# A change to a kernel

A Trainium2 kernel in Tile for eight cores. Each change is traced through the code before it is run; then its result is given, and at the end why.

## The inputs

From the reference program:

~~~python
D_MODEL = 1024
BATCH = 1
SEQ = 512
DEPTH = 2
HEAD_DIM = 64
ROPE_DIMS = HEAD_DIM // 4
ROPE_THETA = 500000.0
Q_BLOCK = 128
CONV_W = 3
CONV_WIDTH = 512
DIFF_HEADS = 4
DIFF_V_DIM = 2 * HEAD_DIM
NSA_HEADS = 8
NSA_GROUPS = 2
NSA_HPG = NSA_HEADS // NSA_GROUPS
CMP_BLOCK = 32
CMP_STRIDE = 16
SEL_BLOCK = 64
SEL_TOPK = 16
N_LOCAL_SEL = 2
WINDOW = 512
PHI_HIDDEN = 128
BRANCH_WIDTH = 512
N_BRANCHES = 3
D_FF = 2816
ALPHA = (2 * DEPTH) ** 0.25
BETA = (8 * DEPTH) ** -0.25
LN_EPS = 1e-5
NEG = -1e30
BIG = 1e30
COL_SIZES = (CONV_WIDTH, CONV_WIDTH, CONV_WIDTH,
             DIFF_HEADS * 2 * HEAD_DIM, DIFF_HEADS * 2 * HEAD_DIM, DIFF_HEADS * DIFF_V_DIM,
             NSA_HEADS * HEAD_DIM, 6 * NSA_GROUPS * HEAD_DIM, N_BRANCHES * NSA_HEADS,
             N_BRANCHES * D_MODEL)
D_IN = sum(COL_SIZES)
SPLIT_POINTS = tuple(int(c) for c in np.cumsum(COL_SIZES)[:-1])
kernel_name = 'hybrid_conv_diffattn_nsa_trunk'
_drawn_inputs = setup_float32
def setup_float32(seed: int = 0) -> dict:
    key = jax.random.key(0)
    k = jax.random.split(key, 20)
    def nrm(kk, shape, scale):
        return jax.random.normal(kk, shape, jnp.float32) * scale
    return {
        'x': nrm(k[0], (BATCH, SEQ, D_MODEL), 1.0),
        'w_in': nrm(k[1], (DEPTH, D_MODEL, D_IN), D_MODEL ** -0.5),
        'conv_a_w': nrm(k[2], (DEPTH, CONV_W, CONV_WIDTH), CONV_W ** -0.5),
        'diff_lambda': nrm(k[3], (DEPTH, 4, HEAD_DIM), 0.1),
        'diff_subln': 1.0 + nrm(k[4], (DEPTH, DIFF_V_DIM), 0.02),
        'nsa_cmp_pos': nrm(k[5], (DEPTH, 2, CMP_BLOCK, HEAD_DIM), 0.1),
        'nsa_phi_w1': nrm(k[6], (DEPTH, 2, CMP_BLOCK * HEAD_DIM, PHI_HIDDEN), (CMP_BLOCK * HEAD_DIM) ** -0.5),
        'nsa_phi_w2': nrm(k[7], (DEPTH, 2, PHI_HIDDEN, HEAD_DIM), PHI_HIDDEN ** -0.5),
        'w_branch': nrm(k[8], (DEPTH, N_BRANCHES, BRANCH_WIDTH, D_MODEL), BRANCH_WIDTH ** -0.5),
        'w_o': nrm(k[9], (DEPTH, D_MODEL, D_MODEL), BETA * D_MODEL ** -0.5),
        'ln1_g': 1.0 + nrm(k[10], (DEPTH, D_MODEL), 0.02),
        'ln1_b': nrm(k[11], (DEPTH, D_MODEL), 0.02),
        'ffn_w_up': nrm(k[12], (DEPTH, D_MODEL, 2 * D_FF), D_MODEL ** -0.5),
        'ffn_conv_w': nrm(k[13], (DEPTH, CONV_W, 2 * D_FF), CONV_W ** -0.5),
        'ffn_conv_b': nrm(k[14], (DEPTH, 2 * D_FF), 0.02),
        'ffn_w_down': nrm(k[15], (DEPTH, D_FF, D_MODEL), BETA * D_FF ** -0.5),
        'ln2_g': 1.0 + nrm(k[16], (DEPTH, D_MODEL), 0.02),
        'ln2_b': nrm(k[17], (DEPTH, D_MODEL), 0.02),
    }
def setup_float32(seed=0):
    import zlib
    import numpy as np
    out = dict(_drawn_inputs(seed))
    spreads = {}
    factors = {'diff_lambda': 6.817, 'diff_subln': 8.0, 'nsa_cmp_pos': 8.0, 'ffn_conv_b': 5.922}
    for name, (base, spread) in spreads.items():
        noise = np.random.default_rng([zlib.crc32(name.encode()), seed]).standard_normal(out[name].shape)
        drawn = base * np.exp(spread * noise) if base else spread * noise
        out[name] = __import__('jax').numpy.asarray(drawn.astype(out[name].dtype))
    for name, factor in factors.items():
        out[name] = (out[name] * factor).astype(out[name].dtype)
    return out
def setup_inputs():
    return {k: jnp.asarray(v).astype(jnp.bfloat16) for k, v in setup_float32(0).items()}
~~~

## The kernel

This version passes the check below. Parts that the changes do not touch are left out, as marked.

~~~python
import math
import ml_dtypes
import numpy as np
import concourse.bass as bass
from concourse import mybir
AF = mybir.ActivationFunctionType
ALU = mybir.AluOpType
AX = mybir.AxisListType
BF = mybir.dt.bfloat16
F32 = mybir.dt.float32
S = 512
D = 1024
DEPTH = 2
DFF = 2816
FC = DFF // 8
ALPHA = (2 * DEPTH) ** 0.25
EPS = 1e-5
NEGM = -1e30
NCMP = 31
ZC = 1027
ALL8 = ("core_a", "core_b", "hbm")
DBG = None
def input_shard_spec():
    return {
        "conv_a_w": (None, None, ALL8),
        "w_branch": (None, None, None, ALL8),
        "w_o": (None, None, ALL8),
        "ffn_w_down": (None, ALL8, None),
    }
# ... lines 30 to 62 left out
def kernel(tc, ins, outs):
    nc = tc.nc
    out = outs[0]
    V, A, P, T = nc.vector, nc.scalar, nc.gpsimd, nc.tensor
# ... lines 67 to 76 left out
    NTB, NTP, NTF = tb.shape[1], tp.shape[2], tf.shape[1]
    def dbg(name, ap):
        if DBG is not None:
            DBG(nc, name, ap)
    from contextlib import ExitStack
    with ExitStack() as es:
# ... lines 83 to 88 left out
        def MM():
            return pmm.tile([128, 512], F32, tag="mm", name="mm")
        TT = MM
        cb = cpool.tile([128, NTB], BF, name="cb")
        xt = one.tile([128, 4, D], BF, tag="xt", name="xt")
# ... lines 94 to 97 left out
        cp = cpool.tile([128, NTP], BF, name="cp")
        cf = cpool.tile([128, NTF], F32, name="cf")
# ... lines 100 to 107 left out
        nhalf = cpool.tile([128, 2], F32, name="nhalf")
        V.memset(nhalf[:], -0.5)
        yR = [xpool.tile([128, 8, 384], BF, name=f"yR{h}") for h in range(2)]
        mR = [xpool.tile([128, 8, 256], BF, name=f"mR{h}") for h in range(2)]
        gR = [[xpool.tile([128, 8, 256], BF, name=f"gR{n}{h}") for h in range(2)] for n in range(2)]
        sR = [[xpool.tile([128, 8, 4], F32, name=f"sR{n}{h}") for h in range(2)] for n in range(2)]
        dR = [xpool.tile([128, 8, 256], BF, name=f"dR{h}") for h in range(2)]
        shared = [t[:] for grpt in (yR, mR, dR, *gR, *sR) for t in grpt]
        cc = es.enter_context(tc.collective(replica_groups=[list(range(8))], shared_outs=shared, sems=28))
        semi = [0]
        w_in = ins["w_in"]
        def seg(l, off, wd):
            return w_in[l][:, bass.ds(off, wd)].rearrange("(k p) c -> p k c", p=128)
        def loads(l, s, which, gated):
            def go(dst, src):
                if gated:
                    z = dst
                    while len(z.shape) > 2:
                        z = z[:, 0]
                    V.memset(z[0:1, 0:1], 0.0)
                nc.sync.dma_start(out=dst, in_=src)
            if "wt" in which:
                s.wt = wpool.tile([128, 8, ZC], BF, tag="wt", name=f"wt{l}")
# ... lines 131 to 145 left out
                ]:
                    go(s.wt[:, :, c : c + wd], seg(l, off, wd))
                    yield
            if "w1" in which:
                s.w1 = wpool.tile([128, 32, 128], BF, tag="w1", name=f"w1_{l}")
                s.w2 = wpool.tile([128, 2, 64], BF, tag="w2", name=f"w2_{l}")
                for kv in range(2):
                    w1s = ins["nsa_phi_w1"][l, kv].rearrange("(j d) h -> d j h", d=64)
                    for j in range(0, 32, 16):
                        go(s.w1[64 * kv : 64 * kv + 64, j : j + 16], w1s[:, j : j + 16])
                        yield
                go(s.w2[:], ins["nsa_phi_w2"][l].rearrange("v h d -> h v d"))
                yield
            if "wg" in which:
                s.wg = wpool.tile([128, 8, 384], BF, tag="wg", name=f"wg{l}")
                for b in range(3):
                    go(s.wg[:, :, 128 * b : 128 * b + 128], seg(l, pid * 128 + (4376 + 1024 * b), 128))
                    yield
            if "br" in which:
                wac = wpool.tile([128, 8, 128], BF, tag="wac", name=f"wac{l}")
                wb = wpool.tile([128, 4, 128], BF, tag="wb", name=f"wb{l}")
                wo = wpool.tile([128, 8, 128], BF, tag="wo", name=f"wo{l}")
                s.br = wac, wb, wo
                w = ins["w_branch"]
                go(wac[0:64], w[l, 0].rearrange("(r p) c -> p r c", p=64))
# ... lines 171 to 176 left out
            if "ffn" in which:
                wu = wpool.tile([128, 8, 768], BF, tag="wu", name=f"wu{l}")
                wd_ = wpool.tile([128, 3, D], BF, tag="wd", name=f"wd{l}")
                s.ffn = wu, wd_
                up = ins["ffn_w_up"][l]
                V.memset(wu[:, :, 384 + FC : 768], 0.0)
# ... lines 183 to 197 left out
        L = [St() for _ in range(DEPTH)]
        for _ in loads(0, L[0], ("wt", "w1", "wg", "br", "ffn"), False):
            pass
        mpar = cp[:, 0:256]
# ... lines 202 to 207 left out
        r1 = one.tile([1, 2 * 192], BF, name="r1")
        P.dma_start(out=r1[:], in_=ins["conv_a_w"].rearrange("l j c -> (l j c)").rearrange("(a f) -> a f", a=1))
        posr = one.tile([32, 2, 2, 64], BF, name="posr")
        P.dma_start(out=posr[:], in_=ins["nsa_cmp_pos"].rearrange("l v j d -> j l v d"))
        lr = one.tile([1, 2, 4, 64], BF, name="lr")
        P.dma_start(out=lr[:], in_=ins["diff_lambda"].rearrange("(a l) v d -> a l v d", a=1))
        rows = one.tile([128, 128], BF, name="rows")
# ... lines 215 to 219 left out
        rows2 = one.tile([8, 2, FC], BF, name="rows2")
# ... lines 221 to 227 left out
        xo = one.tile([128, 4, 128], BF, name="xo")
# ... lines 229 to 231 left out
        gbo = [cpool.tile([2, 2, 128], BF, name=f"gbo{n}") for n in range(2)]
# ... lines 233 to 238 left out
        gbf = cpool.tile([2, D], BF, name="gbf")
# ... lines 240 to 249 left out
        prm = cpool.tile([128, 128], F32, name="prm")
        fpr = cpool.tile([128, 6, 8], F32, name="fpr")
        gbT = cpool.tile([128, 2, 2, 8, 2], BF, name="gbT")
        caw = cpool.tile([128, 2, 3, 64], BF, name="caw")
        nlam = cpool.tile([128, 2], F32, name="nlam")
        slg = cpool.tile([128, 2], F32, name="slg")
        posT = cpool.tile([128, 2, 32], BF, name="posT")
        diag = [cpool.tile([128, 6, 3, 128], BF, name=f"dg{l}") for l in range(2)]
        def own(ln, gb, l):
            i = 64 + 2 * (2 * ln + gb) + l
            return prm[:, i : i + 1]
        def fconv(l, au, j, t):
            i = 3 * l + j if j < 3 else 6 + l
            return fpr[:, 3 * au + t, i : i + 1]
        nl = one.tile([1, 2], F32, name="nl")
        def params0():
            lp = one.tile([1, 2, 2, 64], F32, name="lp")
            lr4 = lr[:].rearrange("a l (v w) d -> a l v w d", w=2)
            V.tensor_tensor(lp[:], lr4[:, :, :, 0, :], lr4[:, :, :, 1, :], ALU.mult)
            ls = one.tile([1, 2, 2], F32, name="ls")
            V.tensor_reduce(ls[:], lp[:], AX.X, ALU.add)
            A.activation(ls[:], ls[:], AF.Exp)
            V.tensor_tensor(nl[:], ls[:, :, 1], ls[:, :, 0], ALU.subtract)
            for l in range(2):
                li = 0.8 - 0.6 * math.exp(-0.3 * l)
                V.tensor_scalar(nl[:, l : l + 1], nl[:, l : l + 1], -li, None, ALU.add)
        def params1():
            pt = TT()
            T.matmul(pt[:, 0:384], ones_b[0:1, :], r1[:], start=True, stop=True)
            T.matmul(pt[:, 384:386], ones_f[0:1, :], nl[:], start=True, stop=True)
            for l in range(2):
                T.matmul(pt[:, 400 + 32 * l : 432 + 32 * l], posr[:, l].rearrange("j v d -> j (v d)"), ident[0:32, 0:32], start=True, stop=True)
            V.tensor_copy(caw[:], pt[:, 0:384].rearrange("p (l j c) -> p l j c", l=2, j=3))
            V.tensor_copy(nlam[:], pt[:, 384:386])
            V.tensor_copy(posT[:], pt[:, 400:464].rearrange("p (l j) -> p l j", l=2))
        def params2():
            pt = TT()
            T.matmul(pt[:, 0:128], rows[:], ident, start=True, stop=True)
            for au in range(2):
                for t in range(3):
                    n = 128 if t < 2 else 96
                    i = 128 + 8 * (3 * au + t)
                    T.matmul(pt[0:n, i : i + 8], rows2[:, au, 128 * t : 128 * t + n], ident[0:8, 0:8], start=True, stop=True)
            V.memset(fpr[:], 0.0)
            V.tensor_copy(prm[:], pt[:, 0:128])
            for au in range(2):
                V.tensor_copy(fpr[:, 3 * au : 3 * au + 2], pt[:, 128 + 24 * au : 144 + 24 * au].rearrange("p (t i) -> p t i", t=2))
                V.tensor_copy(fpr[0:96, 3 * au + 2], pt[0:96, 144 + 24 * au : 152 + 24 * au])
            for ln in range(2):
                for g in range(2):
                    V.tensor_scalar(
                        gbT[:, ln, :, :, g], prm[:, 32 * ln + 16 * g : 32 * ln + 16 * g + 16].rearrange("p (l k) -> p l k", l=2),
                        2.0 * g - 1.0, None, ALU.mult,
                    )
            for l in range(2):
                li = 0.8 - 0.6 * math.exp(-0.3 * l)
                V.tensor_scalar(slg[:, l : l + 1], prm[:, 72 + l : 73 + l], 1.0 - li, None, ALU.mult)
        def make_diag(l):
            for t in range(6):
                for j in range(3):
                    if j == 1:
                        V.tensor_scalar(diag[l][:, t, j, :], ident, fconv(l, t // 3, j, t % 3), None, ALU.mult)
                    else:
                        A.activation(diag[l][:, t, j, :], ident, AF.Copy, scale=fconv(l, t // 3, j, t % 3))
                yield
        def bcast(dst, src, pattern=None, a2a=False):
            sem = cc.sems[semi[0]]
            semi[0] += 1
            if a2a:
                cc.remote_dma_broadcast_einops(dst, src, remote_sem=sem, rearrange="R p S f -> S p R f")
            else:
                cc.remote_dma_broadcast_einops(dst, src, remote_sem=sem, repeat="R p f -> S p R f")
            cc.wait_inc(sem, 16, acquire=[dst])
        class Norm:
            def __init__(self, l, n, h, col=True):
                self.col = col
                st = work.tile([128, 2, 2], F32, tag="st", name="st")
                V.tensor_reduce(st[:].rearrange("p b s -> p (b s)"), sR[n][h][:].rearrange("p r s -> p s r"), AX.X, ALU.add)
                m2 = work.tile([128, 2], F32, tag="m2", name="m2")
                V.tensor_tensor(m2[:], st[:, :, 0], st[:, :, 0], ALU.mult)
                ve = work.tile([128, 2], F32, tag="ve", name="ve")
                V.scalar_tensor_tensor(ve[:], st[:, :, 1], EPS, m2[:], ALU.add, ALU.subtract)
                self.rstd = work.tile([128, 2], F32, tag="rstd", name="rstd", bufs=4)
                P.tensor_tensor(self.rstd[:], ve[:], nhalf[:, 0:2], ALU.pow)
                self.nsb = work.tile([128, 2, 3], BF, tag="nsb", name="nsb", bufs=4)
                V.tensor_copy(self.nsb[:, :, 0], st[:, :, 0])
                V.tensor_tensor(self.nsb[:, :, 1], ve[:], self.rstd[:], ALU.mult)
                V.tensor_copy(self.nsb[:, :, 2], self.rstd[:])
            def fin(self):
                nsb = self.nsb
                pt = TT()
                for b in range(2):
                    T.matmul(pt[0:2, 256 + 128 * b : 384 + 128 * b], nsb[:, b, 0:2], ident, start=True, stop=True)
                if self.col:
                    for b in range(2):
                        T.matmul(
                            pt[:, 128 * b : 128 * b + 128], nsb[:, b, 2:3].broadcast_to([128, 128]), ident,
                            start=True, stop=True,
                        )
                self.rows = work.tile([2, 256], BF, tag="lnr", name="lnr", bufs=4)
                V.tensor_copy(self.rows[:], pt[0:2, 256:512])
                if self.col:
                    self.bc = work.tile([128, 256], F32, tag="lbc", name="lbc", bufs=4)
                    A.copy(self.bc[:], pt[:, 0:256])
        def gw(dst, w, ln, l, ncol):
            nt = (ncol + 127) // 128
            nf = ncol // 128
            pt = MM()
            gc = one.tile([128, 9, 2], BF, tag="gc", name="gc")
            for c in range(nt):
                n = min(128, ncol - 128 * c)
                for k in range(8):
                    T.matmul(pt[0:n, 2 * c : 2 * c + 2], w[:, k, 128 * c : 128 * c + n], gbT[:, ln, l, k, :], start=(k == 0), stop=(k == 7))
            V.tensor_copy(gc[:, 0:nf], pt[:, 0 : 2 * nf].rearrange("p (c g) -> p c g", g=2))
            if nt > nf:
                n = ncol - 128 * nf
                V.tensor_copy(gc[0:n, nf], pt[0:n, 2 * nf : 2 * nf + 2])
            yield
            for c0 in range(0, nt, 4):
                pt = MM()
                c1 = min(c0 + 4, nt)
                for c in range(c0, c1):
                    n = min(128, ncol - 128 * c)
                    T.matmul(pt[0:2, 128 * (c - c0) : 128 * (c - c0) + n], gc[0:n, c, :], ident[0:n, 0:n], start=True, stop=True)
                m = min(ncol, 128 * c1) - 128 * c0
                V.tensor_copy(dst[:, 128 * c0 : 128 * c0 + m], pt[0:2, 0:m])
            yield
        def resid_send(l, n, h, ps, scale, xa_ap):
            r = work.tile([128, 256], BF, tag="r", name="r")
            V.scalar_tensor_tensor(r[:], ps, scale, xa_ap, ALU.mult, ALU.add)
            rg = work.tile([128, 256], BF, tag="rg", name="rg", bufs=4)
            V.tensor_scalar(rg[:], r[:], own(n, 0, l), None, ALU.mult)
            bcast(gR[n][h][:], rg[:])
            sq = work.tile([128, 256], BF, tag="sq", name="sq")
            A.activation(sq[:], r[:], AF.Square)
            def send():
                pt = TT()
                for b in range(2):
                    T.matmul(pt[:, 2 * b : 2 * b + 1], r[:, 128 * b : 128 * b + 128], ones_b[:, 0:1], start=True, stop=True)
                    T.matmul(pt[:, 2 * b + 1 : 2 * b + 2], sq[:, 128 * b : 128 * b + 128], ones_b[:, 0:1], start=True, stop=True)
                ss = work.tile([128, 4], F32, tag="ss4", name="ss4", bufs=4)
                V.tensor_scalar(ss[:], pt[:, 0:4], 1.0 / D, None, ALU.mult)
                bcast(sR[n][h][:], ss[:])
            return rg, send
        evi = [0]
        def evac(dst, src, sc=None):
            evi[0] += 1
            if evi[0] % 2:
                if sc is None:
                    V.tensor_copy(dst, src)
                else:
                    V.tensor_scalar(dst, src, sc, None, ALU.mult)
            else:
                A.activation(dst, src, AF.Copy, scale=1.0 if sc is None else sc)
        def layer_tiles(l):
            s = L[l]
            s.zq = one.tile([128, 4, 640], BF, tag="zq", name="zq")
            s.vsw = one.tile([128, 4, 2, 65], BF, tag="vsw", name="vsw")
            s.vd = one.tile([128, 4, 129], BF, tag="vd", name="vd")
            s.zc = one.tile([128, 4, 195], BF, tag="zc", name="zc")
            P.memset(s.vsw[:, :, :, 64:65], 1.0)
            P.memset(s.vd[:, :, 128:129], 1.0)
            s.kdT = one.tile([128, 512], BF, tag="kdT", name="kdT")
            s.qdT = one.tile([128, 256], BF, tag="qdT", name="qdT")
            s.kswT = one.tile([128, 512], BF, tag="kswT", name="kswT")
            s.nqT = one.tile([128, 512], BF, tag="nqT", name="nqT")
            s.kcvT = one.tile([128, 512], BF, tag="kcvT", name="kcvT")
            s.yt = one.tile([128, 4, 128], BF, tag="yt", name="yt")
            s.up = one.tile([128, 4, 3, 64], BF, tag="up", name="up")
            s.ng = one.tile([128, 4, 3], F32, tag="ng", name="ng")
            s.tg = one.tile([128, 3, 512], BF, tag="tg", name="tg")
            s.oc = one.tile([128, 4, 64], F32, tag="oc", name="oc")
            s.hb = one.tile([128, 2], F32, tag="hb", name="hb")
            s.hg = one.tile([128, 2, NCMP], BF, tag="hg", name="hg")
            s.kcc = one.tile([64, NCMP], BF, tag="kcc", name="kcc")
            s.xa = work.tile([128, 512], BF, tag="xa", name="xa")
            s.nin = [None, None]
            s.nmid = [None, None]
            s.rg1 = [None, None]
            s.rg2 = [None, None]
        def ffn_tiles(l):
            s = L[l]
            s.hbuf = one.tile([128, 6, 514], BF, tag="xt", name="hbuf")
            P.memset(s.hbuf[:, :, 0:2], 0.0)
            s.xb = work.tile([128, 512], BF, tag="xa", name="xb")
            s.gbu = one.tile([2, 768], BF, tag="gbu", name="gbu")
            return gw(s.gbu, s.ffn[0], 0, l, 768)
        def fold_in(l):
            s = L[l]
            s.gbz = one.tile([2, ZC], BF, name="gbz")
            s.gbg = one.tile([2, 384], BF, name="gbg")
            yield from gw(s.gbz, s.wt, 1, l - 1, ZC)
            yield from gw(s.gbg, s.wg, 1, l - 1, 384)
        ZCH = ((0, 384), (384, 704), (704, 1027))
        def Z(l, h):
            s = L[l]
            xh = gR[1][h]
            zq, vsw, vd, zc = s.zq, s.vsw, s.vd, s.zc
            def open_(b, c, k1=8, pt=None):
                c0, c1 = ZCH[c]
                k0 = 0 if pt is None else 4
                pt = pt or MM()
                for k in range(k0, k1):
                    T.matmul(pt[:, 0 : c1 - c0], xh[:, k, 128 * b : 128 * b + 128], s.wt[:, k, c0:c1], start=(k == 0), stop=(k == 7 and l == 0))
                return pt
            def close(pt, b, c):
                c0, c1 = ZCH[c]
                B = 2 * h + b
                sc = None
                if l > 0:
                    T.matmul(pt[:, 0 : c1 - c0], s.nin[h].rows[:, 128 * b : 128 * b + 128], s.gbz[:, c0:c1], start=False, stop=True)
                    sc = s.nin[h].rstd[:, b : b + 1]
                if c == 0:
                    evac(zq[:, B, 64:448], pt[:, 0:384], sc)
                elif c == 1:
                    evac(zq[:, B, 448:640], pt[:, 0:192], sc)
                    evac(vsw[:, B, :, 0:64], pt[:, 192:320].rearrange("p (w d) -> p w d", w=2), sc)
                else:
                    evac(vd[:, B, 0:128], pt[:, 0:128], sc)
                    evac(zc[:, B, :], pt[:, 128:323], sc)
            pts = []
            if l > 0 and h == 0:
                s.nin[h] = Norm(l - 1, 1, h)
            for c in range(2):
                for b in range(2):
                    if l > 0 and h == 1 and (b, c) == (0, 1):
                        s.nin[h] = Norm(l - 1, 1, h)
                    if l > 0 and (b, c) == (1, 1):
                        pts.append((open_(b, c, 4), b, c))
                        s.nin[h].fin()
                        open_(b, c, 8, pts[-1][0])
                        continue
                    pts.append((open_(b, c), b, c))
                    if l == 0:
                        close(*pts.pop())
                    if (b, c) != (1, 1):
                        yield
            for p in pts:
                close(*p)
            yield
            zh = zq[:, 2 * h : 2 * h + 2, 64:576].rearrange("p b (n d) -> p b n d", d=64)
            cB = c16[:, 2 * h : 2 * h + 2].unsqueeze(2).broadcast_to([128, 2, 8, 16])
            sB = s16[:, 2 * h : 2 * h + 2].unsqueeze(2).broadcast_to([128, 2, 8, 16])
            ta = work.tile([128, 2, 8, 16], F32, tag="ropa", name="ropa")
            tb2 = work.tile([128, 2, 8, 16], F32, tag="ropb", name="ropb")
            for b in range(2):
                V.tensor_tensor(ta[:, b], zh[:, b, :, 0:16], cB[:, b], ALU.mult)
                V.tensor_tensor(tb2[:, b, :, 0:8], zh[:, b, :, 8:16], sB[:, b, :, 0:8], ALU.mult)
                V.tensor_tensor(tb2[:, b, :, 8:16], zh[:, b, :, 0:8], sB[:, b, :, 8:16], ALU.mult)
                V.tensor_tensor(zh[:, b, :, 0:16], ta[:, b], tb2[:, b], ALU.add)
            V.tensor_copy(zq[:, 2 * h : 2 * h + 2, 0:64], zq[:, 2 * h : 2 * h + 2, 64:128])
            for b in range(2):
                close(open_(b, 2), b, 2)
                yield
            hs = slice(256 * h, 256 * h + 256)
            for pair in (((s.kcvT, 512), (s.nqT, 0)), ((s.kswT, 384), (s.kdT, 128))):
                pt = MM()
                for i, (dst, lo) in enumerate(pair):
                    for b in range(2):
                        c = 256 * i + 128 * b
                        T.matmul(pt[:, c : c + 128], zq[:, 2 * h + b, lo : lo + 128], ident, start=True, stop=True)
                V.tensor_copy(pair[0][0][:, hs], pt[:, 0:256])
                A.copy(pair[1][0][:, hs], pt[:, 256:512])
            pt = MM()
            for b in range(2):
                T.matmul(pt[:, 64 * b : 64 * b + 64], zq[:, 2 * h + b, 256:384], sel, start=True, stop=True)
            evac(s.qdT[:, 128 * h : 128 * h + 128], pt[:, 0:128])
            yield
        def XA(l, h):
            s = L[l]
            hs = slice(256 * h, 256 * h + 256)
            pt = MM()
            if l == 0:
                for b in range(2):
                    T.matmul(pt[:, 128 * b : 128 * b + 128], xo[:, 2 * h + b, :], ident, start=True, stop=True)
                A.activation(s.xa[:, hs], pt[:, 0:256], AF.Copy, scale=ALPHA)
            else:
                T.matmul(pt[:, 0:256], ident, L[l - 1].rg2[h][:], start=True, stop=False)
                T.matmul(pt[:, 0:256], gbo[1][:, l - 1, :], s.nin[h].rows[:], start=False, stop=True)
                V.scalar_tensor_tensor(s.xa[:, hs], pt[:, 0:256], ALPHA, s.nin[h].bc[:], ALU.mult, ALU.mult)
        def CONV(l, h):
            s = L[l]
            zc, up = s.zc, s.up
            uu = work.tile([128, 2, 64], BF, tag="uu", name="uu")
# ... lines 534 to 539 left out
            for b in range(2):
                B = 2 * h + b
                po = pt[:, 64 * b : 64 * b + 64]
                T.matmul(po, ident, up[:, B, 2, :], start=True, stop=False)
                T.matmul(po, sh1, up[:, B, 1, :], start=False, stop=False)
                if B > 0:
                    T.matmul(po, cr1, up[:, B - 1, 1, :], start=False, stop=False)
                    T.matmul(po, cr2, up[:, B - 1, 0, :], start=False, stop=False)
                T.matmul(po, sh2, up[:, B, 0, :], start=False, stop=True)
            V.tensor_tensor(
                s.yt[:, 2 * h : 2 * h + 2, 0:64],
# ... lines 551 to 557 left out
        def CMP(l, h):
            s = L[l]
            n0, n1 = (0, 15) if h == 0 else (15, NCMP)
            nn = n1 - n0
            B0 = 2 * h
            ph = [TT(), TT()]
            for j in range(32):
                for kv in range(2):
                    sl = slice(64 * kv, 64 * kv + 64)
                    T.matmul(ph[kv][:, 0:nn], s.w1[sl, j, :], s.kcvT[sl, j + 16 * n0 : j + 16 * (n1 - 1) + 1 : 16], start=(j == 0), stop=(j == 31))
            if h == 0:
                for kv in range(2):
                    sl = slice(64 * kv, 64 * kv + 64)
                    for j in range(32):
                        T.matmul(ph[kv][:, 32:33], s.w1[sl, j, :], posT[sl, l, j : j + 1], start=(j == 0), stop=(j == 31))
                for kv in range(2):
                    V.tensor_copy(s.hb[:, kv : kv + 1], ph[kv][:, 32:33])
# ... lines 575 to 577 left out
            vcc = work.tile([NCMP, 65], BF, tag="vcc", name="vcc")
# ... lines 579 to 587 left out
            for b in range(2):
                B = B0 + b
                T.matmul(p4[:, b, :], s.nqT[0:64, 128 * B : 128 * B + 128], s.kcc[:, 0:n1], start=True, stop=False)
                T.matmul(p4[:, b, :], ident, cmpm[:, B, 0:n1], start=False, stop=True)
            mx = work.tile([128, 2], F32, tag="cmx", name="cmx")
            V.tensor_reduce(mx[:], p4, AX.X, ALU.max)
            sc_ = work.tile([128, 2, NCMP], F32, tag="csc", name="csc")
            V.tensor_tensor(sc_[:, :, 0:n1], p4, mx[:].unsqueeze(2).broadcast_to([128, 2, n1]), ALU.subtract)
            pc = work.tile([128, 2, NCMP], BF, tag="cpc", name="cpc")
# ... lines 597 to 601 left out
            pcT = work.tile([NCMP, 256], BF, tag="pcT", name="pcT")
# ... lines 603 to 608 left out
            rc = work.tile([128, 2], F32, tag="crc", name="crc")
# ... lines 610 to 614 left out
        def ATT(l, h):
            s = L[l]
            ys = work.tile([128, 384], BF, tag="ys", name="ys")
            units = [(0, 2 * h), (0, 2 * h + 1), (1, 0)]
            def par_(u):
                kind, B = u
                if kind == 0:
                    return s.nqT, slice(128 * B, 128 * B + 128), s.kswT, B + 1
                return s.qdT, slice(128 * h, 128 * h + 128), s.kdT, 2 * (h + 1)
            def S_(u):
# ... lines 625 to 627 left out
                for w in range(2):
                    sl = slice(64 * w, 64 * w + 64)
                    T.matmul(s2[w][:, 0:nk], qT[sl, qs], kT[sl, 0:nk], start=True, stop=True)
                mk, mn = (cmask, 128) if u[0] == 0 else (mpar, 256)
                for w in range(2):
                    T.matmul(s2[w][:, nk - mn : nk], ident, mk, start=False, stop=True, skip_group_check=True)
                nm = work.tile([128, 2], BF, tag="nm", name="nm", bufs=3)
                for w in range(2):
                    V.tensor_reduce(nm[:, w : w + 1], s2[w][:, 0:nk], AX.X, ALU.max, negate=True)
                return nm
            def ST_(u, nm):
                qT, qs, kT, nkb = par_(u)
                nk = 128 * nkb
                mk, nmb = (cmask, 1) if u[0] == 0 else (mpar, 2)
                st = [MM(), MM()]
                for w in range(2):
# ... lines 644 to 647 left out
                    for j in range(nmb):
                        c = nk - 128 * nmb + 128 * j
                        T.matmul(st[w][:, c : c + 128], mk[:, 128 * j : 128 * j + 128], ident, start=False, stop=True, skip_group_check=True)
                for j in range(nkb):
                    for w in range(2):
                        sl = slice(64 * w, 64 * w + 64)
                        T.matmul(
                            st[w][:, 128 * j : 128 * j + 128], kT[sl, 128 * j : 128 * j + 128], qT[sl, qs],
                            start=False, stop=True, skip_group_check=True,
                        )
                pT = work.tile([128, 2, 512], BF, tag="pT", name="pT")
# ... lines 659 to 661 left out
            def AV_(u, pT):
                _, _, _, nkb = par_(u)
                dv = 65 if u[0] == 0 else 129
                po = TT()
                for w in range(2):
                    for j in range(nkb):
                        T.matmul(
                            po[:, dv * w : dv * w + dv], pT[:, w, 128 * j : 128 * j + 128],
                            s.vsw[:, j, w, :] if u[0] == 0 else s.vd[:, j, :], start=(j == 0), stop=(j == nkb - 1),
                        )
                po2 = po[:, 0 : 2 * dv].rearrange("p (w d) -> p w d", w=2)
                cs = work.tile([128, 2], F32, tag="cs", name="cs")
                V.reciprocal(cs[:], po2[:, :, dv - 1])
                if u[0] == 0:
                    B = u[1]
                    V.tensor_tensor(cs[:], cs[:], s.ng[:, B, 1:3], ALU.mult)
                    t1 = work.tile([128, 64], F32, tag="t1", name="t1")
# ... lines 679 to 682 left out
                t1 = work.tile([128, 128], F32, tag="t1d", name="t1d")
                V.tensor_scalar(t1[:], po2[:, 1, 0:128], cs[:, 1:2], None, ALU.mult)
                od = work.tile([128, 128], F32, tag="od", name="od")
                V.scalar_tensor_tensor(od[:], po2[:, 0, 0:128], cs[:, 0:1], t1[:], ALU.mult, ALU.add)
                sq = work.tile([128, 128], F32, tag="sqd", name="sqd")
                ssd = work.tile([128, 1], F32, tag="ssd", name="ssd")
# ... lines 689 to 691 left out
                ob = work.tile([128, 128], BF, tag="ob", name="ob")
                V.tensor_scalar(ob[:], od[:], ssd[:], None, ALU.mult)
                return ob
            def OUT(u, ob):
                pt = TT()
                if u[0] == 0:
                    b = u[1] - 2 * h
                    T.matmul(pt[:, 0:128], s.yt[:, u[1], :], ident, start=True, stop=True)
                    evac(ys[:, 128 * b : 128 * b + 128], pt[:, 0:128])
                else:
                    T.matmul(pt[:, 0:128], ob[:], ident, start=True, stop=True)
                    V.tensor_scalar(ys[:, 256:384], pt[:, 0:128], slg[:, l : l + 1], None, ALU.mult)
# ... lines 704 to 720 left out
            OUT(u1, None)
            bcast(yR[h][:], ys[:])
            dbg(f"ys{l}{h}", ys[:])
            yield
        def G(l, h):
            s = L[l]
            xh = gR[1][h]
            gs = slice(256 * h, 256 * h + 256)
            for g0, ng in ((0, 2), (2, 1)):
                pt = MM()
                for g in range(ng):
                    for k in range(8):
                        T.matmul(
                            pt[:, 256 * g : 256 * g + 256], s.wg[:, k, 128 * (g0 + g) : 128 * (g0 + g) + 128], xh[:, k, :],
                            start=(k == 0 and g == 0), stop=(k == 7 and l == 0), skip_group_check=True,
                        )
                    if l > 0:
                        T.matmul(
                            pt[:, 256 * g : 256 * g + 256], s.gbg[:, 128 * (g0 + g) : 128 * (g0 + g) + 128], s.nin[h].rows[:],
                            start=False, stop=True, skip_group_check=True,
                        )
                    if g + 1 < ng:
                        yield
                p2 = pt[:, 0 : 256 * ng].rearrange("p (g f) -> p g f", g=ng)
                tt = s.tg[:, g0 : g0 + ng, gs]
                if l > 0:
                    V.tensor_tensor(tt, p2, s.nin[h].bc[:].unsqueeze(1).broadcast_to([128, ng, 256]), ALU.mult)
                    A.activation(tt, tt, AF.Tanh, scale=0.5)
                else:
                    A.activation(tt, p2, AF.Tanh, scale=0.5)
                yield
        def BR(l, h):
            s = L[l]
            wac, wb, wo = s.br
            y = yR[h]
            gs = slice(256 * h, 256 * h + 256)
            pab, pcx = MM(), MM()
            pa, pb = pab[:, 0:256], pab[:, 256:512]
            for r in range(8):
                T.matmul(pa, wac[0:64, r, :], y[0:64, r, 0:256], start=(r == 0), stop=(r == 7))
                T.matmul(pcx[:, 0:256], wac[64:128, r, :], y[64:128, r, 0:256], start=(r == 0), stop=(r == 7))
            for hh in range(4):
                T.matmul(
                    pb.rearrange("p (i q) -> p i q", q=2), wb[:, hh, :],
                    y[:, 2 * hh : 2 * hh + 2, 256:384].rearrange("p q i -> p i q"), start=False, stop=(hh == 3), skip_group_check=True,
                )
            ms = []
            for g, pp in ((0, pa), (2, pcx), (1, pb)):
                m = work.tile([128, 256], BF, tag=f"m{g}", name=f"m{g}")
                V.scalar_tensor_tensor(m[:], s.tg[:, g, gs], 1.0, pp[:, 0:256], ALU.add, ALU.mult)
                ms.append(m)
                if g == 2:
                    V.tensor_tensor(ms[0][:], ms[0][:], ms[1][:], ALU.add)
            mo = work.tile([128, 256], BF, tag="mo", name="mo")
            V.tensor_tensor(mo[:], ms[0][:], ms[2][:], ALU.add)
            bcast(mR[h][:], mo[:])
            dbg(f"mo{l}{h}", mo[:])
        late = []
        def stats():
            while late:
                late.pop(0)()
        def WO(l, h):
            s = L[l]
            pt = MM()
            for r in range(8):
                T.matmul(pt[:, 0:256], s.br[2][:, r, :], mR[h][:, r, :], start=(r == 0), stop=(r == 7))
            s.rg1[h], send = resid_send(l, 0, h, pt[:, 0:256], 0.5, s.xa[:, 256 * h : 256 * h + 256])
            dbg(f"rg1{l}{h}", s.rg1[h][:])
            late.append(send)
        def FFN(l, h):
            s = L[l]
            wu, wd = s.ffn
            hbuf = s.hbuf
            hs = slice(256 * h, 256 * h + 256)
            xh = gR[0][h]
            ff = work.tile([128, 3, 256], BF, tag="ff", name="ff")
            ga = work.tile([128, 3, 256], BF, tag="ga", name="ga")
            def uo(t, q0=0, q1=2, pt=None):
                pt = pt or MM()
                for q in range(q0, q1):
                    for k in range(8):
                        c = 384 * q + 128 * t
                        T.matmul(
                            pt[:, 256 * q : 256 * q + 256], wu[:, k, c : c + 128], xh[:, k, :],
                            start=(k == 0 and q == 0), stop=False, skip_group_check=True,
                        )
                return pt
            def uc(pt, t):
                nrm = s.nmid[h]
                for q in range(2):
                    c = 384 * q + 128 * t
                    T.matmul(pt[:, 256 * q : 256 * q + 256], s.gbu[:, c : c + 128], nrm.rows[:], start=False, stop=True, skip_group_check=True)
                V.tensor_tensor(
                    hbuf[:, t : t + 4 : 3, 2 + 256 * h : 258 + 256 * h], pt[:].rearrange("p (q f) -> p q f", q=2),
                    nrm.bc[:].unsqueeze(1).broadcast_to([128, 2, 256]), ALU.mult,
                )
            def cv(t):
                pt = MM()
                for q in range(2):
                    for j in range(3):
                        T.matmul(
                            pt[:, 256 * q : 256 * q + 256], diag[l][:, 3 * q + t, j, :], hbuf[:, 3 * q + t, 256 * h + j : 256 * h + j + 256],
                            start=(j == 0), stop=(j == 2),
                        )
                A.activation(ga[:, t, :], pt[:, 0:256], AF.Gelu, bias=fconv(l, 0, 3, t))
                V.scalar_tensor_tensor(ff[:, t, :], pt[:, 256:512], fconv(l, 1, 3, t), ga[:, t, :], ALU.add, ALU.mult)
            p = []
            for t in range(3):
# ... lines 829 to 834 left out
                if t == 0:
                    s.nmid[h] = Norm(l, 0, h)
                yield
            for t in range(3):
                uc(p[t], t)
            yield
            pt = TT()
            T.matmul(pt[:, 0:256], ident, s.rg1[h][:], start=True, stop=False)
            T.matmul(pt[:, 0:256], gbo[0][:, l, :], s.nmid[h].rows[:], start=False, stop=True)
            V.scalar_tensor_tensor(s.xb[:, hs], pt[:, 0:256], ALPHA, s.nmid[h].bc[:], ALU.mult, ALU.mult)
            for t in range(3):
                cv(t)
                yield
            ds = work.tile([128, 8, 256], BF, tag="ds", name="ds")
            pts = []
            def dn(i, t):
                kt = 128 if t < 2 else 96
                for q in range(2):
                    c = 128 * (2 * i + q)
                    T.matmul(
                        pts[i][:, 256 * q : 256 * q + 256], wd[0:kt, t, c : c + 128], ff[0:kt, t, :],
                        start=(t == 0 and q == 0), stop=(t == 2), skip_group_check=True,
                    )
            for i in range(4):
                pts.append(MM())
                dn(i, 0)
                dn(i, 1)
# ... lines 862 to 864 left out
            for i in range(4):
                dn(i, 2)
                evac(ds[:, 2 * i : 2 * i + 2, :], pts[i][:].rearrange("p (q f) -> p q f", q=2))
            bcast(dR[h][:], ds[:], a2a=True)
            dbg(f"ds{l}{h}", ds[:])
            dbg(f"xb{l}{h}", s.xb[:, hs])
            yield
        def RED(l, h):
            s = L[l]
            pt = MM()
            for r in range(8):
                T.matmul(pt[:, 0:256], ident, dR[h][:, r, :], start=(r == 0), stop=(r == 7))
            s.rg2[h], send = resid_send(l, 1, h, pt[:, 0:256], 1.0, s.xb[:, 256 * h : 256 * h + 256])
            dbg(f"rg2{l}{h}", s.rg2[h][:])
            late.append(send)
        def FIN(h):
            xh = gR[1][h]
            pts = []
            def fo(b, c):
                pt = MM()
                for k in range(4):
                    T.matmul(
                        pt[:, 128 * k : 128 * k + 128], xh[:, 4 * c + k, 128 * b : 128 * b + 128], ident,
                        start=(k == 0), stop=True, skip_group_check=True,
                    )
                return pt
            def fc(pt, b, c, ob, nrm):
                T.matmul(pt[:], nrm.rows[:, 128 * b : 128 * b + 128], gbf[:, 512 * c : 512 * c + 512], start=False, stop=True, skip_group_check=True)
                if c:
                    V.tensor_scalar(ob[:, 512:1024], pt[:], nrm.rstd[:, b : b + 1], None, ALU.mult)
                else:
                    A.activation(ob[:, 0:512], pt[:], AF.Copy, scale=nrm.rstd[:, b : b + 1])
            p0, p1 = fo(0, 0), fo(0, 1)
            nrm = Norm(DEPTH - 1, 1, h, col=False)
            nrm.fin()
            for b in range(2):
                ob = work.tile([128, D], BF, tag="fin", name="fin")
                if b:
                    p0, p1 = fo(1, 0), fo(1, 1)
                fc(p0, b, 0, ob, nrm)
                fc(p1, b, 1, ob, nrm)
                B = 2 * h + b
                (nc.sync if b == 0 else nc.scalar).dma_start(out=out[0, 128 * B : 128 * B + 128, :], in_=ob[:])
        from itertools import chain
        def once(f):
            f()
            yield
        def seq(*parts):
            return chain.from_iterable(once(p) if callable(p) else p for p in parts)
        def drain(*parts):
            for _ in seq(*parts):
                pass
        def weave(dense, sparse, n=1):
            for _ in dense:
                for _ in range(n):
                    next(sparse, None)
        def both(dense, other, n=1):
            for _ in dense:
                for _ in range(n):
                    next(other, None)
                yield
        def at(dense, events):
            todo = list(events)
            for i, _ in enumerate(dense):
                for e in [e for e in todo if e[0] == i + 1]:
                    todo.remove(e)
                    e[1]()
                yield
            for e in todo:
                e[1]()
        M = mybir.EngineType
        es.enter_context(tc.manual_schedule(engines={M.PE, M.Activation, M.DVE, M.Pool}))
        def sparse(l, h):
            c, a = CMP(l, h), ATT(l, h)
            CONV(l, h)
            yield
            for step in (c, a), (c, a), (c,), (a,), (c,), (c,), (a,), (a,), (a,):
                for g in step:
                    next(g, None)
                yield
        pf = iter(())
        fold = iter(())
        for l in range(DEPTH):
            last = l + 1 == DEPTH
            layer_tiles(l)
            sa, sb = sparse(l, 0), sparse(l, 1)
            if l == 0:
                params0()
                drain(at(Z(0, 0), [(4, params1)]))
                XA(0, 0)
                zb = at(Z(0, 1), [(1, params2), (4, lambda: XA(0, 1))])
                next(zb)
                next(zb)
                dg = make_diag(0)
                weave(both(zb, dg), sa)
                fg = seq(dg, ffn_tiles(0))
                weave(both(G(0, 0), fg), sa)
                drain(sa, fg)
            else:
                drain(at(both(Z(l, 0), pf), [(1, lambda: drain(fold)), (5, lambda: RED(l - 1, 1)), (6, stats)]))
                XA(l, 0)
                weave(both(G(l, 0), pf), sa)
                drain(pf)
                fg = ffn_tiles(l)
                weave(both(Z(l, 1), fg), sa)
                drain(sa)
                XA(l, 1)
            pf = iter(()) if last else loads(l + 1, L[l + 1], ("wt", "w1", "wg", "br"), True)
            weave(both(G(l, 1), pf), sb)
            BR(l, 0)
            for _ in range(3):
                next(sb)
            WO(l, 0)
            next(sb)
            stats()
            next(sb)
            dg = iter(()) if last else make_diag(1)
            weave(at(both(FFN(l, 0), pf, 2), [(4, lambda: BR(l, 1)), (7, lambda: WO(l, 1)), (8, stats)]), sb)
            drain(sb)
            fold = iter(()) if last else seq(dg, fold_in(l + 1))
            weave(at(both(FFN(l, 1), pf, 2), [(3, lambda: RED(l, 0)), (4, stats)]), fold, 1)
            drain(pf)
            if not last:
                pf = loads(l + 1, L[l + 1], ("ffn",), True)
        FIN(0)
        RED(DEPTH - 1, 1)
        stats()
        FIN(1)
~~~

## The check

Each version is built for the chip and then run in the instruction-level simulator with its race detector on. The run must end, and the outputs must be finite and agree with the reference within bounds. A version can fail by a data race, a semaphore race, a deadlock, NaN or inf, wrong values, a read of memory that it has not written, or a refusal by the build. The simulator fills memory that was never written with NaN and refuses most reads of bytes that still belong to an earlier tile. Tile gives a tile its slot at its first write; tiles of one tag take their slots in the order in which the code first writes them, while other ready work may be reordered; a deadlock over slots is found when the kernel is built.

## Change 1, to the kernel above

~~~diff
--- before.py
+++ after.py
@@ -312,7 +312,8 @@
                     else:
                         A.activation(diag[l][:, t, j, :], ident, AF.Copy, scale=fconv(l, t // 3, j, t % 3))
                 yield
-        def bcast(dst, src, pattern=None, a2a=False):
+        pfq = [iter(())]
+        def bcast(dst, src, pfn=3, a2a=False):
             sem = cc.sems[semi[0]]
             semi[0] += 1
             if a2a:
@@ -320,6 +321,8 @@
             else:
                 cc.remote_dma_broadcast_einops(dst, src, remote_sem=sem, repeat="R p f -> S p R f")
             cc.wait_inc(sem, 16, acquire=[dst])
+            for _ in range(pfn):
+                next(pfq[0], None)
         class Norm:
             def __init__(self, l, n, h, col=True):
                 self.col = col
@@ -389,7 +392,7 @@
                     T.matmul(pt[:, 2 * b + 1 : 2 * b + 2], sq[:, 128 * b : 128 * b + 128], ones_b[:, 0:1], start=True, stop=True)
                 ss = work.tile([128, 4], F32, tag="ss4", name="ss4", bufs=4)
                 V.tensor_scalar(ss[:], pt[:, 0:4], 1.0 / D, None, ALU.mult)
-                bcast(sR[n][h][:], ss[:])
+                bcast(sR[n][h][:], ss[:], 0)
             return rg, send
         evi = [0]
         def evac(dst, src, sc=None):
@@ -472,14 +475,18 @@
                 s.nin[h] = Norm(l - 1, 1, h)
             for c in range(2):
                 for b in range(2):
-                    if l > 0 and h == 1 and (b, c) == (0, 1):
-                        s.nin[h] = Norm(l - 1, 1, h)
-                    if l > 0 and (b, c) == (1, 1):
+                    if l > 0 and (b, c) == ((1, 1) if h == 0 else (0, 1)):
                         pts.append((open_(b, c, 4), b, c))
                         s.nin[h].fin()
                         open_(b, c, 8, pts[-1][0])
+                        if h == 1:
+                            while pts:
+                                close(*pts.pop(0))
+                            yield
                         continue
                     pts.append((open_(b, c), b, c))
+                    if l > 0 and h == 1 and (b, c) == (0, 0):
+                        s.nin[h] = Norm(l - 1, 1, h)
                     if l == 0:
                         close(*pts.pop())
                     if (b, c) != (1, 1):
@@ -942,7 +949,6 @@
                 for g in step:
                     next(g, None)
                 yield
-        pf = iter(())
         fold = iter(())
         for l in range(DEPTH):
             last = l + 1 == DEPTH
@@ -959,18 +965,23 @@
                 weave(both(zb, dg), sa)
                 fg = seq(dg, ffn_tiles(0))
                 weave(both(G(0, 0), fg), sa)
-                drain(sa, fg)
+                drain(fg)
             else:
-                drain(at(both(Z(l, 0), pf), [(1, lambda: drain(fold)), (5, lambda: RED(l - 1, 1)), (6, stats)]))
+                drain(at(Z(l, 0), [(1, lambda: drain(fold)), (5, lambda: RED(l - 1, 1)), (6, stats)]))
                 XA(l, 0)
-                weave(both(G(l, 0), pf), sa)
-                drain(pf)
+                weave(G(l, 0), sa)
+                drain(pfq[0])
                 fg = ffn_tiles(l)
                 weave(both(Z(l, 1), fg), sa)
-                drain(sa)
+                drain(fg)
+            nl_ = l + 1
+            pfq[0] = iter(()) if last else chain(
+                loads(nl_, L[nl_], ("wt", "wg", "w1", "br"), True), loads(nl_, L[nl_], ("ffn",), True)
+            )
+            weave(G(l, 1), seq(sa, sb))
+            drain(sa)
+            if l > 0:
                 XA(l, 1)
-            pf = iter(()) if last else loads(l + 1, L[l + 1], ("wt", "w1", "wg", "br"), True)
-            weave(both(G(l, 1), pf), sb)
             BR(l, 0)
             for _ in range(3):
                 next(sb)
@@ -979,13 +990,10 @@
             stats()
             next(sb)
             dg = iter(()) if last else make_diag(1)
-            weave(at(both(FFN(l, 0), pf, 2), [(4, lambda: BR(l, 1)), (7, lambda: WO(l, 1)), (8, stats)]), sb)
+            weave(at(FFN(l, 0), [(3, lambda: BR(l, 1)), (7, lambda: WO(l, 1)), (8, stats)]), sb)
             drain(sb)
             fold = iter(()) if last else seq(dg, fold_in(l + 1))
-            weave(at(both(FFN(l, 1), pf, 2), [(3, lambda: RED(l, 0)), (4, stats)]), fold, 1)
-            drain(pf)
-            if not last:
-                pf = loads(l + 1, L[l + 1], ("ffn",), True)
+            weave(at(FFN(l, 1), [(3, lambda: RED(l, 0)), (4, stats)]), fold, 1)
         FIN(0)
         RED(DEPTH - 1, 1)
         stats()
~~~

### Trace

1. The diff, in order.
 - `bcast` gains `pfn=3` and pulls `next(pfq[0], None)` up to three times after its `wait_inc`. New name `pfq`.
 - The stats send passes `pfn` 0.
 - `Z` for l>0, h==1: `Norm` moves after the first open, `fin` moves to (b,c)=(0,1), and the open tiles are closed there (tag `mm`, `lnr`, `lbc`).
 - `pf` is dropped. `drain(sa, fg)` becomes `drain(fg)`.
 - Layer 1 front: `pf` weaving is removed, `drain(pfq[0])` replaces `drain(pf)`, and `drain(sa)` becomes `drain(fg)`.
 - `pfq[0]` chains wt, wg, w1, br, ffn. `weave(G(l, 1), seq(sa, sb))` follows. `XA(l, 1)` comes after it for l>0.
 - FFN(l,0): the `BR(l, 1)` event goes from 4 to 3.
 - FFN(l,1): `pf` and the later ffn reload are removed.

2. Semaphores. `semi` still advances once per broadcast, and the prefetch pulls take no collective semaphore. Per layer and half there are seven: yR, mR, gR0, sR0, dR, gR1, sR1. 2·2·7 = 28 = `sems=28`. Each wait of 16 has its own semaphore. Closed.

3. `Z(1,1)`. (0,0): open, `Norm`, yield. (1,0): open, yield. (0,1): four matmuls, `fin`, the other four (`k0 = 4`), then `while pts: close(...)`. `close` reads `nin.rows` and `rstd`, written by `fin` and `Norm` before it. (1,1): ordinary open, closed by `for p in pts`. At most three open tiles plus `fin`'s are held, where the old order held four plus `fin`'s. In half 0 the condition is still (1,1). The sum order per bank is unchanged: k=0 starts, and the row matmul stops. Seven yields remain (after (0,0), (1,0) and (0,1), then 4, 5, 6, 7). Closed by the order of `fin` before `close`.

4. `XA(1,1)` moved. It reads `rg2[1]`, `nin[1].rows` and `.bc`; its result `s.xa[:, 256:512]` is first read by `WO(1,1)` inside FFN(1,0), later in the code. `rows` and `bc` have bufs=4, and the next `Norm` after nin[1] is in FFN(1,0). No trouble here.

5. Could a prefetch write a weight whose readers come later? Pulls in layer 0: yR0 1-3, mR0 4-6, gR00 7-9, then twelve more through FFN(0,0), then RED(0,0) 22-24, dR1 25-27, RED(0,1) 28-30. wt was last read in `Z(0,1)`, before the first pull. wg comes after the wt chunks, whose number is left out; only pulls 1-3 fall within `G(0,1)`. w1 and br lie later still. Whether pulls 22-24 reach the `ffn` tiles before FFN(0,1) has read `wd` depends on the left-out chunk counts in `loads`, so this stays open and is not used.

6. How far has `sa` gone in layer 0? `sparse` yields once after `CONV`, then once per step of nine: 10 pulls in all. `a` is advanced at steps 1, 2, 4, 7, 8, 9. `Z(0,1)` has 7 yields, two consumed by `next(zb)`, so five pulls; `G(0,0)` has 3 yields, so three more. That makes 8 pulls: `CONV` and steps 1-7. Previously `drain(sa, fg)` did steps 8 and 9. Now `G(0,1)`'s three yields through `seq(sa, sb)` do step 8, step 9, and then sb's `CONV`. `BR(0,0)` follows step 9, where the ATT(0,0) broadcast is out. Half 0 is in order.

7. The same count for `sb` in layer 0. After `G(0,1)`: 1 pull (three before the change). `for _ in range(3): next(sb)`: 4. After `WO`: 5. After `stats`: 6. In the FFN weave each yield of `at` is followed by one pull: after yield 1, pull 7 (step 6, `c`); after yield 2, pull 8 (step 7, `a`). At i=2, `at` fires event 3 before it yields: `BR(0,1)`. At that point steps 8 and 9 have not been traced. `a` has been advanced at steps 1, 2, 4, 7: four times of six.

8. Does `BR(0,1)` need those steps? It does `y = yR[h]` and `T.matmul(pa, wac[0:64, r, :], y[0:64, r, 0:256], ...)`. The only writer of `yR[1]` is `bcast(yR[h][:], ys[:])`, the last act of `ATT(0,1)` after `OUT(u1, None)`. The body between `OUT` and that line is left out, so its yield count is not printed. Only if ATT ended within four advances would the broadcast precede. Could it? The schedule gives ATT two more advances, `(a,), (a,)`, as its tail. Those would be empty if four sufficed; three units with score, softmax, AV and output stages fit the six given. The count is an inference, but a strong one.

9. Check against the old code and layer 1. Old layer 0: 3+3+1+1 = 8, plus three pulls before event 4, at least 10, so all of sb was out. Layer 1 now: `G(1,0)` 3 and `Z(1,1)` 7 finish `sa`, so `G(1,1)` gives sb 3 pulls; 3+3+1+1+2 = 10 before event 3. Layer 1 just fits; layer 0 is two pulls short, exactly the two that `sa` consumed in `G(0,1)`.

10. Consequence. The tracked dependencies follow code order: a read traced ahead of the broadcast's `wait_inc(..., acquire=[dst])` gets no wait on that semaphore. In layer 0 no earlier code writes `yR[1]`; the printed lines contain no memset of it. TensorE's MATMULs start and complete in program order, as the Trainium skill's TensorE page states, so these matmuls precede the transposes in `OUT(u1)` that feed this core's own `ys`. On the first core to reach it, the peers' broadcasts also lie behind the peers' own `BR(0,1)`. The bytes read are therefore NaN-filled, never written. On a slow core a peer's remote write may also land during the read, a secondary race.

11. Weighing. First met is the read of unwritten `yR[1]` by `BR(0,1)` in layer 0, which does not depend on timing once ATT needs more than four advances. NaN in `mo` and the remote-write race are its followers. The possible slot trouble of step 5 rests on unseen counts. Remaining doubt: the left-out yields of ATT, and whether the fault is reported as the unwritten read or as its NaN. Forecast: failure by a read of memory never written.

Verdict before the run: it reads memory that it has not written, or goes out of bounds (chance of passing: 9 in 100).

### Result

The version read memory that it had not written, or went out of bounds.

~~~text
concourse.bass_interp.WorkerFailure: Worker process crashed during simulation: 1 (exit code 1), 2 (exit code 1), 3 (exit code 1), 6 (exit code 1), 8 (exit code 1)
Worker 1 raised RuntimeError: Attempt to read data for sbuf tensor yR1_133 (id: 12) accessed memory that's uninitialized
(The other workers' errors are in this exception's `raised`, and on stderr.)
~~~

## Trying a fix

Steps 7, 8 and 10 found this fault: the message's yR1_133 is `yR[1]`, read by `BR(0,1)` before `ATT(0,1)` is traced to its broadcast. The repair must finish `sb` first; draining it inside event 3 does so in both layers, whatever earlier weaves consumed.

~~~diff
--- before.py
+++ after.py
@@ -991,5 +991,5 @@
             next(sb)
             dg = iter(()) if last else make_diag(1)
-            weave(at(FFN(l, 0), [(3, lambda: BR(l, 1)), (7, lambda: WO(l, 1)), (8, stats)]), sb)
+            weave(at(FFN(l, 0), [(3, lambda: drain(sb, lambda: BR(l, 1))), (7, lambda: WO(l, 1)), (8, stats)]), sb)
             drain(sb)
             fold = iter(()) if last else seq(dg, fold_in(l + 1))
~~~

`drain` runs the two remaining steps of `sb`, so `yR[1]` is announced before `BR(0,1)` reads it; layer 1 has nothing substantial left to drain. Those steps ask for PSUM inside `FFN(0,0)`, a modest risk. The order of the prefetch pulls stays the same. The larger doubt is whether pulls 22 to 24 reach `wu` and `wd` before `FFN(0,1)` has read them, which rests on left-out chunk counts. Chance of passing: 77 in 100.

The patched version passed the check.

The run confirms that tracing the rest of `sb` before `BR(0,1)` clears the fault; the patched version was not run on a chip. The patch cures it and adds no needless order. It gives up the interleaving of the last two steps of `sb` with later FFN yields in layer 0. The forecast's doubt about pulls 22 to 24 rests on left-out lines; the pass does not show its margin.

## Why change 1 failed

The deciding rule is a settled fact of the tools: `cc.wait_inc`, as called here, by itself executes nothing and holds this core's later accesses to the buffers in `acquire=`. A read traced earlier gets no wait.

Before the change, `drain(sa, fg)` left all three `G(0,1)` pulls to `sb`, so it had eleven pulls by event 4, one more than its ten. A chip would be harmed too: the matmuls would take whatever SBUF held, unordered against the peers' pushes (not run).

The trace in hindsight. The forecast was right, by the right cause. Steps 6 and 7 decided it, and their counts hold; step 9's layer 1 total of ten is also correct.

One step is false. Step 5 says "w1 and br lie later still", after wg. `loads` tests `if "w1" in which` before `if "wg" in which`, and the order of the tuple is ignored, so w1 comes straight after wt and before wg. Nothing in the finding rests on it.

Step 8 rested on left-out yields of ATT; the message settles that four advances were not enough. The order of prefetch pulls that step 5 doubts stays in the patched version, which passed the check; the left-out chunk counts still hide the margin. Step 10's secondary remote race was not shown by the run.

To carry over. When generators are rewoven or a drain is removed, recount the pulls each one gets before every fixed event that reads its broadcast buffer, per layer, because an acquire does not hold this core's accesses to that buffer that are traced before it.
